# A change to a kernel

A Trainium2 kernel in Tile. Each change is traced through the code before it is run; then its result is given, and at the end why.

## The inputs

From the reference program:

~~~python
D_MODEL = 1024
BATCH = 1
SEQ = 1024
DEPTH = 2
CHUNK = 64
N_AB = (DEPTH + 1) // 2
N_C = DEPTH // 2
RMS_EPS = 1e-6
RG_WIDTH = D_MODEL
RG_BLOCKS = 16
RG_BLOCK = RG_WIDTH // RG_BLOCKS
RG_CONV = 4
RG_C = 8.0
HG_HEADS = 8
HG_DK = D_MODEL // HG_HEADS
HG_DV = D_MODEL // HG_HEADS
HG_KW = HG_HEADS * HG_DK
HG_VW = HG_HEADS * HG_DV
AB_SPLITS = (RG_WIDTH, RG_WIDTH, HG_KW, HG_KW, HG_VW, HG_VW)
AB_IN = sum(AB_SPLITS)
AB_OUT = RG_WIDTH + HG_VW
RW_HEAD = 64
RW_HEADS = D_MODEL // RW_HEAD
RW_WIDTH = RW_HEADS * RW_HEAD
RW_DECAY_LORA = 64
RW_AAA_LORA = 64
RW_GN_EPS = 64e-5
kernel_name = "hybrid_rglru_hgrn2_rwkv7_trunk"
_first_inputs = setup_inputs
_narrow_inputs = setup_inputs
~~~

The reference program's inputs, by name, type and shape:

~~~text
x: float32 [1, 1024, 1024]
pre_norm: float32 [2, 1024]
post_norm: float32 [2, 1024]
ab_w_in: float32 [1, 1024, 6144]
ab_w_out: float32 [1, 2048, 1024]
rg_conv_w: float32 [1, 4, 1024]
rg_conv_b: float32 [1, 1024]
rg_w_a: float32 [1, 16, 64, 64]
rg_b_a: float32 [1, 1024]
rg_w_x: float32 [1, 16, 64, 64]
rg_b_x: float32 [1, 1024]
rg_lambda: float32 [1, 1024]
hg_lower_bounds: float32 [3, 1024]
hg_out_norm: float32 [1, 128]
rw_mu: float32 [1, 6, 1024]
rw_w_in: float32 [1, 4, 1024, 1024]
rw_w_out: float32 [1, 1024, 1024]
rw_w0: float32 [1, 1024]
rw_w1: float32 [1, 1024, 64]
rw_w2: float32 [1, 64, 1024]
rw_a0: float32 [1, 1024]
rw_a1: float32 [1, 1024, 64]
rw_a2: float32 [1, 64, 1024]
rw_k_k: float32 [1, 1024]
rw_k_a: float32 [1, 1024]
rw_r_k: float32 [1, 16, 64]
rw_ln_w: float32 [1, 1024]
rw_ln_b: float32 [1, 1024]
~~~

## The kernel

This version passes the check below. Parts that the changes do not touch are left out, as marked.

~~~python
from contextlib import ExitStack
import concourse.bass as bass
import concourse.tile as tile
from concourse import mybir
from concourse.masks import make_identity
F32 = mybir.dt.float32
F32R = mybir.dt.float32r
U8 = mybir.dt.uint8
AF = mybir.ActivationFunctionType
ALU = mybir.AluOpType
AX = mybir.AxisListType
PSUM = bass.MemoryType.PSUM
DRAM = bass.MemoryType.DRAM
P = 128
S = 1024
D = 1024
KT = D // P
HALF = 512
# ... lines 19 to 21 left out
VECS = ["pre0", "pre1", "cw0", "cw1", "cw2", "cw3", "cb", "ba", "bx", "lam", "lb0", "lb1", "lb2",
        "mu0", "mu1", "mu2", "mu3", "mu4", "mu5", "w0", "a0", "kk", "ka", "rk"]
VIDX = {n: i * KT for i, n in enumerate(VECS)}
NV = len(VECS) * KT
class Net:
    def __init__(self, tc, ctx, a, out):
        self.tc, self.nc, self.ctx, self.a, self.out = tc, tc.nc, ctx, a, out
        self.const = ctx.enter_context(tc.tile_pool(name="const", bufs=1))
        self.dram = ctx.enter_context(tc.tile_pool(name="dram", bufs=1, space=DRAM))
# ... lines 31 to 36 stand in the diff
    def run(self, until=9):
        self.layer0()
        if until == 0:
            self.psx.close()
            return
        self.u1ctx = ExitStack()
        self.u1pool = self.u1ctx.enter_context(self.pool("u1", KT, side="right"))
        self.earlyx = ExitStack()
        self.early = self.earlyx.enter_context(self.pool("early", KT, side="right"))
        self.layer1_consts()
        with ExitStack() as cx:
            self.out0(cx)
        if until == 1:
            self.u1ctx.close()
# ... lines 51 to 61 stand in the diff
        nc, c = self.nc, self.const
        self.ident = c.tile([P, P], F32, name="ident")
        make_identity(nc, self.ident)
        self.vec = c.tile([P, NV], F32, name="vec")
        nc.sync.dma_start(out=self.vec, in_=self.a["vec"])
        self.mhalf = c.tile([P, 64], F32, name="mhalf")
# ... lines 68 to 73 left out
    def mask_from(self, pool, tmp, name, shape, conds):
# ... lines 75 to 83 left out
        for pat, base, cm in conds:
            nc.gpsimd.affine_select(out=view, in_=view, pattern=pat, compare_op=ALU.is_ge, fill=0.0,
                                    base=base, channel_multiplier=cm)
# ... lines 87 to 89 left out
    def weights(self, cx, name, units, bufs):
        self.wp = cx.enter_context(self.pool(name, bufs))
        self.order, self.ahead = list(units), None
    def load_unit(self):
        nc, i = self.nc, self.order.pop(0)
        parts = []
        for h in range(2):
            w = self.wp.tile([P, 1024], F32, name="w", bufs=2)
            nc.gpsimd.dma_start(out=w, in_=self.a["W"][i, :, h * 1024:(h + 1) * 1024])
            hi = self.wp.tile([P, 1024], F32R, name="wh")
            nc.scalar.copy(hi, w)
            lo = self.wp.tile([P, 1024], F32R, name="wl")
            nc.gpsimd.tensor_sub(lo, w, hi.bitcast(F32))
            parts.append((hi, lo))
        return parts
    def unit(self):
        w = self.ahead or self.load_unit()
        self.ahead = self.load_unit() if self.order else None
        return w
    def split(self, x, hi, lo, eng=None):
        self.nc.scalar.copy(hi, x)
        (eng or self.nc.vector).tensor_sub(lo, x, hi.bitcast(F32))
    def dense_t2(self, w, e, uh, ul, th):
        nc = self.nc
        ps = self.psd.tile([P, HALF], F32, name="mm")
        for k in range(KT):
            wh, wl = w[k // 4]
            c = k % 4 * 256 + e * P
            a, b = uh[th][k], ul[th][k]
            nc.tensor.matmul(ps, lhsT=wh[:, c:c + P], rhs=a, start=(k == 0), stop=False)
            nc.tensor.matmul(ps, lhsT=wh[:, c:c + P], rhs=b, start=False, stop=False)
            nc.tensor.matmul(ps, lhsT=wl[:, c:c + P], rhs=a, start=False, stop=(k == KT - 1))
            if k % 4 == 3:
                yield
        return ps
    def dense_t(self, *args):
        g = self.dense_t2(*args)
        try:
            while True:
                next(g)
        except StopIteration as e:
# ... lines 131 to 137 stand in the diff
            c = slice(k % 4 * 256, (k % 4 + 1) * 256)
            h, l = w[k // 4][0][:, c], w[k // 4][1][:, c]
            nc.tensor.matmul(ps, lhsT=a, rhs=h, start=(k == 0), stop=False)
            nc.tensor.matmul(ps, lhsT=a, rhs=l, start=False, stop=False)
            nc.tensor.matmul(ps, lhsT=b, rhs=h, start=False, stop=(k == KT - 1))
        return ps
# ... lines 144 to 159 left out
    def norm_rows(self, pool, x, sq):
# ... lines 161 to 163 left out
        return self.rstd(pool, ss, 1, 1.0 / D, EPS)
    def layer0(self):
        tc, nc, a = self.tc, self.nc, self.a
        with ExitStack() as cx:
            self.weights(cx, "wp0", [b + j for j in range(4) for b in (16, 20, 8, 12)]
                         + [b + j for j in range(4) for b in (0, 4)], 6)
            up = cx.enter_context(self.pool("u0", 2))
            u3 = lambda n: [up.tile([P, KT, HALF], F32R, name=n) for _ in range(2)]
            uh3, ul3 = u3("uh"), u3("ul")
            uh, ul = ([[t[:, k, :] for k in range(KT)] for t in u] for u in (uh3, ul3))
            with ExitStack() as c2:
                xp = c2.enter_context(self.pool("xp", 3))
                gain = xp.tile([P, D], F32, name="gain", bufs=1)
                for tt in range(8):
                    x = xp.tile([P, D], F32, name="x")
                    nc.sync.dma_start(out=x, in_=a["x"][tt * P:(tt + 1) * P, :])
                    if tt == 0:
                        nc.sync.dma_start(out=gain, in_=a["rows"][2:3, :].broadcast_to([P, D]))
                    sq = xp.tile([P, D], F32, name="sq", bufs=2)
                    r = self.norm_rows(xp, x, sq)
                    nc.vector.scalar_tensor_tensor(x, x, r, gain, ALU.mult, ALU.mult)
                    th, sl = tt // 4, slice(tt % 4 * P, (tt % 4 + 1) * P)
                    for kh in range(2):
                        ps = self.pss.tile([P, 4, P], F32, name="sm")
# ... lines 188 to 190 left out
                        ks = slice(kh * 4, kh * 4 + 4)
                        self.split(ps, uh3[th][:, ks, sl], ul3[th][:, ks, sl])
            with ExitStack() as c2:
                self.hgrn(c2, uh, ul)
            with ExitStack() as c2:
                self.rglru(c2, uh, ul)
    def hgrn(self, cx, uh, ul):
        tc, nc, a = self.tc, self.nc, self.a
        c = cx.enter_context(self.pool("hgc", 1))
        big = cx.enter_context(self.pool("hgbig", 3))
        hp = cx.enter_context(self.pool("hg", 2))
        stp = cx.enter_context(self.pool("hgst", 4))
# ... lines 203 to 219 left out
        for b in (1, 2, 4, 8, 16):
# ... lines 221 to 224 left out
            nc.vector.tensor_copy(lev[b].rearrange("p (c n) -> p c n", c=4),
                                  m.rearrange("p (o n) -> p o n", o=1).broadcast_to([P, 4, 64]))
        trees = []
        def dense():
            for j in range(4):
                VG = []
                for name in ("V", "G"):
                    w = self.unit()
                    VG.append([big.tile([P, 4, 256], F32, name=name) for _ in range(2)])
                    for tt in range(8):
                        ps = self.dense_n(w, uh, ul, tt)
                        o = VG[-1][tt // 4][:, tt % 4, :]
                        if name == "V":
                            nc.vector.tensor_copy(o, ps)
                        else:
                            sg = hp.tile([P, 256], F32, name="sg")
                            nc.scalar.activation(sg, ps, AF.Sigmoid)
                            nc.vector.tensor_mul(o, ps, sg)
                        yield
                wq = self.unit()
                wf = self.unit()
                st = [None, None]
                for th in range(2):
                    tr = []
                    for hd in range(2):
                        hh = 2 * j + hd
                        pq = yield from self.dense_t2(wq, hd, uh, ul, th)
                        sg = hp.tile([P, HALF], F32, name="sgq")
                        nc.scalar.activation(sg, pq, AF.Sigmoid)
                        Q = hp.tile([P, HALF], F32, name="Q", bufs=4)
                        nc.vector.tensor_mul(Q, pq, sg)
                        pf = yield from self.dense_t2(wf, hd, uh, ul, th)
                        F = hp.tile([P, HALF], F32, name="F", bufs=4)
                        nc.scalar.activation(F, pf, AF.Sigmoid)
# ... lines 259 to 265 left out
        for _ in dense():
# ... lines 267 to 271 left out
    def advance(gens):
        try:
            next(gens[0])
        except StopIteration:
            gens.pop(0)
    def hgrn_half(self, hp, stp, th, tr, st, diag, lev):
        nc = self.nc
        ST, tot = [], []
        for Q, F, K, V, G, row in tr:
            S_ = hp.tile([P, 4, P], F32, name="ST", bufs=4)
            nc.gpsimd.memset(S_, 0.0)
            ps = self.pss.tile([P, 4, P], F32, name="sm")
# ... lines 284 to 295 left out
                ps = self.pss.tile([P, 4, 64], F32, name="sm")
# ... lines 297 to 329 left out
        for i, (Q, F, K, V, G, row) in enumerate(tr):
            ps = self.pss.tile([P, 4, P], F32, name="sm")
# ... lines 332 to 335 left out
            pz = self.pss.tile([P, 4, P], F32, name="sm")
            for c in range(4):
                nc.tensor.matmul(pz[:, c, :], lhsT=KN[:, c, :], rhs=V[:, c, :], start=True, stop=True)
            po = self.pss.tile([P, 4, P], F32, name="sm")
# ... lines 340 to 361 left out
            ps = self.pss.tile([P, 4, P], F32, name="sm")
# ... lines 363 to 419 left out
                        ps = self.pss.tile([P, HALF], F32, name="sm")
# ... lines 421 to 453 left out
    def out0(self, cx):
# ... lines 455 to 461 left out
        mp = cx.enter_context(self.pool("mg", 16))
        rp = cx.enter_context(self.pool("rows", 1))
        self.mt = rp
        post = rp.tile([P, D], F32, name="post", bufs=1)
        nc.sync.dma_start(out=post, in_=a["rows"][0:1, :].broadcast_to([P, D]))
        for th in range(2):
# ... lines 468 to 476 left out
            Y = [rp.tile([P, D], F32, name="Y", bufs=4) for _ in range(4)]
            for dh in range(2):
                ps = [self.psd.tile([P, HALF], F32, name="mm") for _ in range(4)]
# ... lines 480 to 491 left out
                for t4 in range(4):
                    nc.scalar.copy(Y[t4][:, dh * HALF:(dh + 1) * HALF], ps[t4])
            for t4 in range(4):
                tt = th * 4 + t4
                y = Y[t4]
                x = rp.tile([P, D], F32, name="xr")
                nc.sync.dma_start(out=x, in_=a["x"][tt * P:(tt + 1) * P, :])
                sq = rp.tile([P, D], F32, name="sq1")
                r = self.norm_rows(rp, y, sq)
                nc.vector.scalar_tensor_tensor(y, y, r, post, ALU.mult, ALU.mult)
                nc.vector.tensor_add(y, y, x)
                nc.sync.dma_start(out=self.x1d[tt * P:(tt + 1) * P, :], in_=y)
                r = self.norm_rows(rp, y, sq)
                nc.vector.tensor_scalar(y, y, r, None, ALU.mult)
            for k in range(KT):
                ps = self.pss.tile([P, HALF], F32, name="sm")
                for t4 in range(4):
                    nc.tensor.transpose(ps[:, t4 * P:(t4 + 1) * P], Y[t4][:, k * P:(k + 1) * P], self.ident)
                o = 1 + th * HALF
                nc.scalar.mul(self.ut[k][:, o:o + HALF], ps, self.v("pre1", k))
            if th == 0:
                self.rmix = self.mixes(self.early, 0, 0)
# ... lines 514 to 519 left out
    def mixes(self, mp, p, th, eng=None):
        hi = [mp.tile([P, HALF], F32R, name=f"xh{th}") for _ in range(KT)]
        lo = [mp.tile([P, HALF], F32R, name=f"xl{th}") for _ in range(KT)]
        for k in range(KT):
            m = self.mt.tile([P, HALF], F32, name="mix", bufs=2)
            self.mix(p, k, th, m)
            self.split(m, hi[k], lo[k], eng)
        return hi, lo
    def layer1_consts(self):
        nc, c = self.nc, self.const
        self.egc = c.tile([P, 16, KT], F32, name="egc")
        self.bon = c.tile([P, 8, 2, KT], F32, name="bon")
# ... lines 532 to 540 left out
    def layer1_proj(self):
        tc, nc, a = self.tc, self.nc, self.a
        dt = lambda n, s: self.dram.tile(s, F32, name=n)
# ... lines 544 to 547 left out
        self.a12d = dt("a12d", [16, 2, 32, KT, 32])
        self.xb = dt("xb", [8, 64, 16, 48])
        self.ytd = dt("ytd", [16, P, HALF])
        self.vd = dt("vd", [S, D])
        self.vbd = dt("vbd", [S, D])
        self.gd = dt("gd", [S, D])
        both = lambda x, y: ((x[0], y[0]), (x[1], y[1]))
        with ExitStack() as cx:
            self.weights(cx, "wp2", range(32, 48), 4)
            mp = cx.enter_context(self.pool("mx", KT))
            with ExitStack() as c2:
                lp = c2.enter_context(self.pool("lora", 1))
                l2 = lp.tile([P, D], F32, name="l2")
                nc.sync.dma_start(out=l2, in_=a["lora2"])
                LT = lp.tile([P, S], F32, name="LT")
                with ExitStack() as c3:
                    self.mt = c3.enter_context(self.pool("mt", 2))
                    l1 = self.mt.tile([P, KT, P], F32, name="l1", bufs=1)
                    nc.sync.dma_start(out=l1, in_=a["lora1"])
                    hi, lo = both(self.rmix, self.mixes(mp, 0, 1))
                    def receptance(w, j, th):
                        for e2 in range(2):
                            ps = self.dense_t(w, e2, hi, lo, th)
                            o = self.mt.tile([P, HALF], F32, name="r")
                            nc.scalar.copy(o, ps)
                            nc.sync.dma_start(out=self.rd[2 * j + e2, :, th * HALF:(th + 1) * HALF], in_=o)
                    w = [self.unit(), self.unit()]
# ... lines 575 to 577 left out
                    k0 = self.mixes(mp, 1, 0)
                    for th in range(2):
                        sl = slice(th * HALF, (th + 1) * HALF)
                        ps = [self.pss.tile([P, HALF], F32, name="sm") for _ in range(2)]
                        for k in range(KT):
                            for i in range(2):
                                r = slice(i * 64, (i + 1) * 64)
                                m = self.mt.tile([P, HALF], F32, name="mix")
# ... lines 586 to 589 left out
                        nc.scalar.copy(LT[64:128, sl], ps[1][64:128, :])
                    for j in (2, 3):
                        w = self.unit()
                        for th in range(2):
                            receptance(w, j, th)
                    hi, lo = both(k0, self.mixes(mp, 1, 1))
                self.psx.close()
                self.earlyx.close()
                with ExitStack() as c3:
                    kp = c3.enter_context(self.pool("kp", 2))
                    self.sel = kp.tile([P, 2], F32, name="sel", bufs=1)
# ... lines 601 to 603 left out
                    rks = kp.tile([P, KT, 2], F32, name="rks", bufs=1)
                    nc.vector.memset(rks, 0.0)
                    rk = self.vec[:, VIDX["rk"]:VIDX["rk"] + KT]
                    nc.vector.tensor_copy(rks[0:64, :, 0], rk[0:64, :])
                    nc.vector.tensor_copy(rks[64:128, :, 1], rk[64:128, :])
                    cst = kp.tile([P, 8, 64], F32, name="cst", bufs=1)
                    nc.gpsimd.memset(cst, 1.0)
                    nc.gpsimd.memset(cst[:, :, 0:1], 0.0)
                    self.rks, self.cst, self.LT, self.l2 = rks, cst, LT, l2
# ... lines 613 to 618 stand in the diff
                            for e2 in range(2):
                                e = 2 * j + e2
                                pk = self.dense_t(w, e2, hi, lo, th)
# ... lines 622 to 679 stand in the diff
        sl = slice(th * HALF, (th + 1) * HALF)
        cs = slice(th * 8, (th + 1) * 8)
        es = slice(e * P, (e + 1) * P)
        t = lambda n, **kw: kp.tile([P, HALF], F32, name=n, **kw)
        c3 = lambda x: x.rearrange("p (c t) -> p c t", t=64)
        pw = self.pss.tile([P, HALF], F32, name="l")
        nc.tensor.matmul(pw, lhsT=l2[0:64, es], rhs=LT[0:64, sl], start=True, stop=True)
        pa = self.pss.tile([P, HALF], F32, name="l")
# ... lines 688 to 694 left out
        pn = self.pss.tile([P, 4, 2], F32, name="n")
# ... lines 696 to 703 left out
        rn = kp.tile([P, 4, 2], F32, name="rn")
        nc.vector.tensor_scalar(rn, pn, 1e-24, None, ALU.max)
        nc.vector.reciprocal(rn, rn)
        E1 = kp.tile([P, 8, 65], F32, name="E1")
# ... lines 708 to 711 left out
        yield
        pr = self.pss.tile([P, HALF], F32, name="n")
        for q in range(4):
            for h in range(2):
                nc.tensor.matmul(pr[64 * h:64 * h + 64, q * P:(q + 1) * P],
                                 lhsT=rn[:, q, h:h + 1].broadcast_to([P, 64]), rhs=self.ident, start=True, stop=True)
# ... lines 718 to 720 left out
        AR = kp.tile([P, 8, P], F32, name="AR", bufs=3)
# ... lines 722 to 724 left out
        nc.gpsimd.tensor_copy(self.egc[:, cs, e], E1[:, :, 64])
# ... lines 726 to 729 left out
        yield
        pb = self.pss.tile([P, 4, 2], F32, name="s")
        for q in range(4):
            nc.tensor.matmul(pb[:, q, :], lhsT=RK[:, q * P:(q + 1) * P], rhs=rks[:, e, :], start=True, stop=True)
        ps = self.pss.tile([P, 8, 64], F32, name="s")
        for c in range(8):
            for h in range(2):
                hs = slice(64 * h, 64 * h + 64)
                nc.tensor.matmul(ps[hs, c, :], lhsT=c3(BT)[hs, c, :], rhs=AR[hs, c, 0:64], start=True, stop=True)
        nc.vector.tensor_copy(self.bon[:, th * 4:(th + 1) * 4, :, e], pb)
        AB = kp.tile([P, 8, 64], F32, name="AB")
        nc.scalar.copy(AB, ps)
        nc.sync.dma_start(out=self.ard[cs, :, e, :].rearrange("c p t -> p c t"), in_=AR)
        for x, o in ((BT, (0, 64)), (KTt, (64, 0))):
            for h in range(2):
                hs = slice(64 * h, 64 * h + 64)
                nc.sync.dma_start(out=self.bkd[cs, hs, e, o[h]:o[h] + 64].rearrange("c p t -> p c t"), in_=c3(x)[hs])
        for h in range(2):
            for i in range(2):
                o = 64 * h + 32 * i
                nc.sync.dma_start(out=self.abd[cs, i * 16 + h * 8 + e].rearrange("c s t -> s c t"),
                                  in_=AB[o:o + 32, :, 32 * i:32 * i + 32])
            nc.sync.dma_start(out=self.a12d[cs, h, :, e, :].rearrange("c s t -> s c t"),
# ... lines 753 to 759 stand in the diff
        nc.gpsimd.memset(self.YI, 0.0)
        for d in range(2):
            for r in range(8):
# ... lines 763 to 774 stand in the diff
            return bass.AP(t.tensor, t.offset + off, [list(t.ap[0])] + dims)
        yield
        def solve(yo, nk, ao):
            for i in range(1, 16):
                n = i + 1
                kd = [[16, nk]] if nk > 1 else []
                k0 = [[0, nk]] if nk > 1 else []
                pr = fv(PR, 0, ([[8 * n, nk]] if nk > 1 else []) + [[n, 8], [1, n]])
                nc.vector.tensor_mul(pr, fv(YP, yo, kd + [[48, 8], [1, n]]),
                                     fv(BL, ao + i, k0 + [[0, 8], [32, n]]))
                yield
                nc.vector.tensor_reduce(fv(YP, yo + i, kd + [[48, 8]]), pr, AX.X, ALU.add)
                yield
        yield from solve(0, 1, 0)
        for q in range(4):
            pr = fv(PR, 0, [[256, 2], [16, 16], [1, 16]])
            nc.vector.tensor_mul(pr, fv(YP, q * 96, [[48, 2], [0, 16], [1, 16]]),
                                 fv(BL, 16, [[0, 2], [1, 16], [32, 16]]))
            yield
            nc.vector.tensor_reduce(YP[:, 2 * q:2 * q + 2, 16:32], pr, AX.X, ALU.add)
            yield
# ... lines 796 to 898 stand in the diff
                for h in range(2):
                    hs = slice(64 * h, 64 * h + 64)
                    nc.tensor.matmul(ps[h][:, q, :], lhsT=BK[hs, eg * 4 + q, :], rhs=GM[hs, h, eg * 4 + q, :],
                                     start=True, stop=True)
            for h in range(2):
                es = slice(eg * 4, eg * 4 + 4)
# ... lines 905 to 923 stand in the diff
        pv = lambda ps: ps.rearrange("p (e v) -> p e v", v=64)
# ... lines 925 to 962 stand in the diff
            hs = slice(64 * h, 64 * h + 64)
            src = (slice(ch * 64, (ch + 1) * 64), slice(h * HALF, (h + 1) * HALF))
            nc.sync.dma_start(out=V[hs], in_=self.vbd[src])
            nc.sync.dma_start(out=G[hs], in_=self.gd[src])
        nc.gpsimd.tensor_add(V, V, self.lnb)
        nc.gpsimd.tensor_mul(V, V, G)
        nc.gpsimd.tensor_mul(G, G, self.lnw)
        m = gp.tile([P, KT], F32, name="m8")
# ... lines 971 to 973 left out
        sq = gp.tile([P, HALF], F32, name="sq2", bufs=1)
        nc.scalar.activation(sq, y, AF.Square)
        va = gp.tile([P, KT], F32, name="va")
        nc.vector.tensor_reduce(va, g3(sq), AX.X, ALU.add)
        r = self.rstd2(gp, va, KT, 1.0 / 64, GN_EPS)
# ... lines 979 to 1020 stand in the diff
    w_in = f["ab_w_in"][0].reshape(KT, P, 24, 256).transpose(2, 1, 0, 3).reshape(24, P, 2048)
    w_out0 = f["ab_w_out"][0].reshape(4, 4, P, 2, 512).transpose(0, 3, 2, 1, 4).reshape(8, P, 2048)
    rw = f["rw_w_in"][0]
    vg = rw[2:].reshape(2, D, KT, 2, 64).transpose(0, 1, 3, 2, 4).reshape(2, D, D)
    rw = np.concatenate([rw[:2], vg], axis=0)
    rw = rw.reshape(4, KT, P, 4, 256).transpose(0, 3, 2, 1, 4).reshape(16, P, 2048)
    w_out1 = f["rw_w_out"][0].reshape(4, 2, 2, 64, D).transpose(0, 2, 1, 3, 4).reshape(D, D)
    w_out1 = w_out1.reshape(2, 4, P, 2, 512).transpose(0, 3, 2, 1, 4).reshape(4, P, 2048)
    W = np.concatenate([w_in, w_out0, rw, w_out1], axis=0)
    src = {"pre0": f["pre_norm"][0], "pre1": f["pre_norm"][1], "cb": f["rg_conv_b"][0], "ba": f["rg_b_a"][0],
# ... lines 1031 to 1041 left out
    rows = np.concatenate([f["post_norm"], f["pre_norm"][:1]])
    ln = np.stack([f["rw_ln_w"][0], f["rw_ln_b"][0]]).reshape(2, KT, 2, 64).transpose(0, 2, 1, 3).reshape(2, 2, HALF)
    arrays = {"x": f["x"][0], "W": W, "vec": vec, "gnorm": f["hg_out_norm"][0].reshape(P, 1),
              "rg_w_a": f["rg_w_a"][0], "rg_w_x": f["rg_w_x"][0], "lora1": lora1, "lora2": lora2, "rows": rows, "ln": ln}
    return {k: np.ascontiguousarray(v) for k, v in arrays.items()}
def kernel(**inputs):
    import concourse.bacc as bacc
    from concourse.bass_utils import run_bass_kernel_spmd
# ... lines 1050 to 1055 left out
    out = nc.dram_tensor("out_0", (S, D), F32, kind="ExternalOutput").ap()
    with tile.TileContext(nc) as tc:
        with ExitStack() as ctx:
            Net(tc, ctx, aps, out).run()
    r = run_bass_kernel_spmd(nc, [arrays], core_ids=[0])
    return r.results[0]["out_0"].reshape(1, S, D)
~~~

## The check

Each version is built for the chip and then run in the instruction-level simulator with its race detector on. The run must end, and the outputs must be finite and agree with the reference within bounds. A version can fail by a data race, a semaphore race, a deadlock, NaN or inf, wrong values, a read of memory that it has not written, or a refusal by the build. The simulator fills memory that was never written with NaN and refuses most reads of bytes that still belong to an earlier tile. Tile gives a tile its slot at its first write; tiles of one tag take their slots in the order in which the code first writes them, while other ready work may be reordered; a deadlock over slots is found when the kernel is built.

## Change 1, to the kernel above

~~~diff
--- before.py
+++ after.py
@@ -31,6 +31,7 @@
         self.psx = ExitStack()
         self.psd = self.psx.enter_context(self.pool("psd", 4, space=PSUM))
         self.pss = self.psx.enter_context(self.pool("pss", 4, space=PSUM))
+        self.dps = lambda: self.psd.tile([P, HALF], F32, name="mm")
         self.consts()
         self.mgd = self.dram.tile([2 * KT, P, S], F32, name="mgd")
         self.x1d = self.dram.tile([S, D], F32, name="x1d")
@@ -51,11 +52,6 @@
             self.psx.close()
             return
         self.layer1_proj()
-        self.psx.close()
-        if until == 2:
-            return
-        self.psb = self.ctx.enter_context(self.pool("psb", 1, space=PSUM))
-        self.layer1_chain()
     def pool(self, name, bufs, **kw):
         return self.tc.tile_pool(name=name, bufs=bufs, reuse_waits="tile", **kw)
     def consts(self):
@@ -131,7 +127,7 @@
             return e.value
     def dense_n(self, w, uh, ul, tt):
         nc = self.nc
-        ps = self.psd.tile([P, HALF], F32, name="mm")[:, 0:256]
+        ps = self.dps()[:, 0:256]
         sl = slice(tt % 4 * P, (tt % 4 + 1) * P)
         for k in range(KT):
             a, b = uh[tt // 4][k][:, sl], ul[tt // 4][k][:, sl]
@@ -613,6 +609,7 @@
                     self.psd = c3.enter_context(self.pool("psd2", 2, space=PSUM))
                     self.pss = c3.enter_context(self.pool("pss2", 2, space=PSUM))
                     run = []
+                    advance = lambda: [g for g in run if next(g, True) is None]
                     for j in range(4):
                         w = self.unit()
                         for th in range(2):
@@ -622,58 +619,135 @@
                                 R = kp.tile([P, HALF], F32, name="R", bufs=3)
                                 nc.sync.dma_start(out=R, in_=self.rd[e, :, th * HALF:(th + 1) * HALF])
                                 run.append(self.prep(kp, e, th, pk, R))
-                                run = [g for g in run if next(g, True) is None]
-                    while run:
-                        run = [g for g in run if next(g, True) is None]
-            self.psx = ExitStack()
-            self.psd = self.psx.enter_context(self.pool("psd3", 4, space=PSUM))
-            self.pss = self.psx.enter_context(self.pool("pss3", 4, space=PSUM))
-            self.mt = cx.enter_context(self.pool("mt2", 3))
-            self.iv = cx.enter_context(self.pool("iv", 2))
-            self.invert_consts()
-            nxt = [self.mixes(mp, 2, th, nc.gpsimd) for th in range(2)]
-            for p in (2, 3):
-                hi, lo = both(*nxt)
-                for j in range(4):
-                    w = self.unit()
-                    cs = slice(j * 256, (j + 1) * 256)
-                    for tt in range(8):
-                        ps = self.dense_n(w, hi, lo, tt)
-                        rs = slice(tt * P, (tt + 1) * P)
-                        o = self.mt.tile([P, 256], F32, name="vg")
-                        if p == 2:
-                            nc.scalar.copy(o, ps)
-                            nc.sync.dma_start(out=self.vd[rs, cs], in_=o)
-                            vb = self.mt.tile([P, 256], F32, name="vb", bufs=2)
-                            g4 = lambda x: x.rearrange("p (g v) -> p g v", v=64)
-                            b = self.bon[:, tt, j // 2, (j % 2) * 4:(j % 2) * 4 + 4]
-                            nc.gpsimd.tensor_mul(g4(vb), g4(o),
-                                                 b.rearrange("p (g o) -> p g o", o=1).broadcast_to([P, 4, 64]))
-                            nc.sync.dma_start(out=self.vbd[rs, cs], in_=vb)
-                        else:
-                            nc.scalar.activation(o, ps, AF.Sigmoid)
-                            nc.vector.tensor_mul(o, ps, o)
-                            nc.sync.dma_start(out=self.gd[rs, cs], in_=o)
-                    if p == 2 and j == 3:
-                        nxt = [self.mixes(mp, 3, th, nc.gpsimd) for th in range(2)]
-                        self.u1ctx.close()
-                        self.wo = self.ctx.enter_context(self.pool("wo", 4, side="right"))
-                        self.W = []
-                    if p == 3 and j > 1:
-                        self.output_weights(46 + j)
-                    if j % 2 == 0:
-                        i = (p - 2) * 4 + j
-                        for _ in zip(self.invert(i), self.invert(i + 1)):
-                            pass
-    def output_weights(self, i):
-        nc = self.nc
-        for h in range(2):
-            w = self.wp.tile([P, 1024], F32, name="w", bufs=2)
-            nc.gpsimd.dma_start(out=w, in_=self.a["W"][i, :, h * 1024:(h + 1) * 1024])
-            hi = self.wo.tile([P, 1024], F32R, name="woh")
-            lo = self.wo.tile([P, 1024], F32R, name="wol")
-            self.split(w, hi, lo, nc.gpsimd)
-            self.W.append((hi, lo))
+                                run = advance()
+                    self.mt = kp
+                    v0 = self.mixes(mp, 2, 0)
+                    run = advance()
+                    run = advance()
+                    v1 = self.mixes(mp, 2, 1)
+                    run = advance()
+                    hi, lo = both(v0, v1)
+            self.chain_phase(cx, mp, hi, lo)
+    def vpiece(self, w, hi, lo, j, tt):
+        nc = self.nc
+        ps = self.dense_n(w, hi, lo, tt)
+        rs, cs = slice(tt * P, (tt + 1) * P), slice(j * 256, (j + 1) * 256)
+        o = self.mt.tile([P, 256], F32, name="vg", bufs=3)
+        nc.scalar.copy(o, ps)
+        nc.sync.dma_start(out=self.vd[rs, cs], in_=o)
+        vb = self.mt.tile([P, 256], F32, name="vb", bufs=2)
+        g4 = lambda x: x.rearrange("p (g v) -> p g v", v=64)
+        b = self.bon[:, tt, j // 2, (j % 2) * 4:(j % 2) * 4 + 4]
+        nc.gpsimd.tensor_mul(g4(vb), g4(o), b.rearrange("p (g o) -> p g o", o=1).broadcast_to([P, 4, 64]))
+        nc.sync.dma_start(out=self.vbd[rs, cs], in_=vb)
+    def gpiece(self, w, hi, lo, j, tt):
+        nc = self.nc
+        ps = self.dense_n(w, hi, lo, tt)
+        rs, cs = slice(tt * P, (tt + 1) * P), slice(j * 256, (j + 1) * 256)
+        o = self.mt.tile([P, 256], F32, name="vg", bufs=3)
+        nc.scalar.activation(o, ps, AF.Sigmoid)
+        nc.vector.tensor_mul(o, ps, o)
+        nc.sync.dma_start(out=self.gd[rs, cs], in_=o)
+    def chain_phase(self, cx, mp, hi, lo):
+        nc, a = self.nc, self.a
+        both = lambda x, y: ((x[0], y[0]), (x[1], y[1]))
+        self.mp = mp
+        self.psb = cx.enter_context(self.pool("psb", 1, space=PSUM))
+        self.nd = 0
+        def dps():
+            self.nd += 1
+            return self.bank("pd" if self.nd % 2 else "pe")
+        self.dps = dps
+        self.big = big = cx.enter_context(self.pool("cb", 1))
+        self.cc = [cx.enter_context(self.pool("cc0", 1))]
+        self.mt = cx.enter_context(self.pool("mt2", 2))
+        ivx = ExitStack()
+        self.iv = ivx.enter_context(self.pool("iv", 2))
+        self.invert_consts()
+        self.merges = []
+        self.solves = [self.solve_pairs(i) for i in (0, 2, 4, 6)]
+        self.SV, self.YTc, self.G, self.Y, self.yd = {}, {}, {}, {}, self.dram.tile([16, P, HALF], F32, name="yd")
+        for j in range(4):
+            w = self.unit()
+            for tt in range(8):
+                self.vpiece(w, hi, lo, j, tt)
+                self.background(4)
+                if j == 3 and tt == 4:
+                    g0 = self.mixes(mp, 3, 0, nc.gpsimd)
+        g1 = self.mixes(mp, 3, 1, nc.gpsimd)
+        self.u1ctx.close()
+        self.cc.append(cx.enter_context(self.pool("cc1", 1, side="right")))
+        hi, lo = both(g0, g1)
+        self.chain_consts()
+        self.values(0)
+        nc.gpsimd.memset(self.SV[0][0:64, 0], 0.0)
+        nc.gpsimd.memset(self.SV[0][64:128, 1], 0.0)
+        for _ in self.gram(0):
+            pass
+        self.dps = lambda: self.bank("po")
+        def gates():
+            for j in range(4):
+                w = self.unit()
+                for tt in range(8):
+                    self.gpiece(w, hi, lo, j, tt)
+                    yield
+        def output():
+            for tt in range(8):
+                yield from self.project(tt)
+        self.fill = gates()
+        for ch in range(16):
+            if ch == 9:
+                while self.solves or self.merges:
+                    self.background(8)
+                ivx.close()
+                self.gp = cx.enter_context(self.pool("gp", 2))
+                self.output_consts()
+                self.output_weights()
+                for c in range(2):
+                    self.norm(c)
+                    self.turn(c)
+                self.fill = output()
+            if ch + 1 < 16:
+                self.values(ch + 1)
+                gr = self.gram(ch + 1)
+            else:
+                gr = iter(())
+            for stage in self.chain(ch):
+                self.background(4)
+                next(gr, None)
+                if ch > 0:
+                    next(self.fill, None)
+            for _ in gr:
+                pass
+        self.norm(15)
+        self.turn(15)
+        for _ in self.fill:
+            pass
+    def background(self, n):
+        for _ in range(n):
+            if not self.solves:
+                break
+            if next(self.solves[0], True) is not None:
+                self.solves.pop(0)
+        if self.merges and next(self.merges[0], True) is not None:
+            self.merges.pop(0)
+    def solve_pairs(self, i):
+        for _ in zip(self.invert(i), self.invert(i + 1)):
+            yield
+        self.merges += [self.merge(ch) for ch in range(2 * i, 2 * i + 4)]
+    def output_weights(self):
+        nc = self.nc
+        self.W = {}
+        for dh in range(2):
+            for kg in range(2):
+                for h in range(2):
+                    w = self.wp.tile([P, 1024], F32, name="w", bufs=2)
+                    nc.gpsimd.dma_start(out=w, in_=self.a["W"][48 + kg * 2 + dh, :, h * 1024:(h + 1) * 1024])
+                    for q in range(2):
+                        hi = self.mp.tile([P, HALF], F32R, name=f"xh{dh}")
+                        lo = self.mp.tile([P, HALF], F32R, name=f"xl{dh}")
+                        self.split(w[:, q * HALF:(q + 1) * HALF], hi, lo, nc.gpsimd)
+                        self.W[kg * 4 + h * 2 + q, dh] = hi, lo
     def prep(self, kp, e, th, pk, R):
         nc = self.nc
         LT, l2, rks, cst = self.LT, self.l2, self.rks, self.cst
@@ -753,7 +827,7 @@
                               in_=AB[64 * h:64 * h + 32, :, 32:64])
     def invert_consts(self):
         nc, iv = self.nc, self.iv
-        self.YT = [iv.tile([P, KT, 64], F32, name=f"YT{i}", bufs=1) for i in range(4)]
+        self.YT = [iv.tile([P, KT, 64], F32, name=f"YT{i}", bufs=1) for i in range(2)]
         for t in self.YT:
             nc.gpsimd.memset(t, 0.0)
         self.YI = iv.tile([P, 8, 48], F32, name="YI", bufs=1)
@@ -763,12 +837,12 @@
                 nc.gpsimd.memset(self.YI[64 * d:64 * d + 64, r, 8 * d + r:48:32], 1.0)
     def invert(self, cp):
         nc, iv = self.nc, self.iv
-        BL = iv.tile([P, 1024], F32, name="BL", bufs=4)
+        BL = iv.tile([P, 1024], F32, name="BL")
         for d in range(2):
             nc.sync.dma_start(out=BL[64 * d:64 * d + 64],
                               in_=self.abd[2 * cp:2 * cp + 2].rearrange("c m s t -> (c m) (s t)"))
         nc.gpsimd.memset(BL[:, 0:1024:33], 1.0)
-        YP = iv.tile([P, 8, 48], F32, name="YP", bufs=3)
+        YP = iv.tile([P, 8, 48], F32, name="YP")
         nc.gpsimd.tensor_copy(YP, self.YI)
         PR = iv.tile([P, 512], F32, name="PR")
         def fv(t, off, dims):
@@ -796,103 +870,89 @@
         yield from solve(16, 2, 528)
         for d in range(2):
             nc.sync.dma_start(out=self.xb[cp, :, 8 * d:8 * d + 8, :], in_=YP[64 * d:64 * d + 64])
-        for c in range(2):
-            ch = 2 * cp + c
-            YT = self.YT[ch % 4]
-            for i in range(2):
-                for h in range(2):
-                    m = c * 32 + i * 16 + h * 8
-                    xv = self.xb[cp, m:m + 8].rearrange("e r t -> r e t")
-                    o = 64 * h + 32 * i
-                    nc.sync.dma_start(out=YT[o:o + 16, :, 32 * i:32 * i + 32], in_=xv[:, :, 0:32])
-                    nc.sync.dma_start(out=YT[o + 16:o + 32, :, 32 * i + 16:32 * i + 32], in_=xv[:, :, 32:48])
-            A12 = iv.tile([P, KT, 32], F32, name="A12", bufs=2)
+    def merge(self, ch):
+        nc, iv, cp = self.nc, self.iv, ch // 2
+        YT = self.YT[ch % 2]
+        for i in range(2):
             for h in range(2):
-                nc.sync.dma_start(out=A12[64 * h:64 * h + 32], in_=self.a12d[ch, h])
-            X1 = iv.tile([P, KT, 32], F32, name="X1", bufs=2)
-            F = iv.tile([P, KT, 32], F32, name="F", bufs=2)
-            nc.vector.transpose(X1.rearrange("p e t -> p (e t)"), YT[:, :, 0:32])
-            ps = self.pss.tile([P, KT, 64], F32, name="sm")
-            for e in range(KT):
-                for h in range(2):
-                    r, r2 = slice(64 * h, 64 * h + 32), slice(64 * h + 32, 64 * h + 64)
-                    nc.tensor.matmul(ps[r2, e, 0:32], lhsT=A12[r, e, :], rhs=X1[r, e, :], start=True, stop=True)
+                m = ch % 2 * 32 + i * 16 + h * 8
+                xv = self.xb[cp, m:m + 8].rearrange("e r t -> r e t")
+                o = 64 * h + 32 * i
+                nc.sync.dma_start(out=YT[o:o + 16, :, 32 * i:32 * i + 32], in_=xv[:, :, 0:32])
+                nc.sync.dma_start(out=YT[o + 16:o + 32, :, 32 * i + 16:32 * i + 32], in_=xv[:, :, 32:48])
+        A12 = iv.tile([P, KT, 32], F32, name="A12", bufs=1)
+        for h in range(2):
+            nc.sync.dma_start(out=A12[64 * h:64 * h + 32], in_=self.a12d[ch, h])
+        yield
+        X1 = iv.tile([P, KT, 32], F32, name="X1", bufs=1)
+        F = iv.tile([P, KT, 32], F32, name="F", bufs=1)
+        nc.vector.transpose(X1.rearrange("p e t -> p (e t)"), YT[:, :, 0:32])
+        yield
+        ps = self.bank("pi").rearrange("p (e t) -> p e t", t=64)
+        for e in range(KT):
             for h in range(2):
-                r2 = slice(64 * h + 32, 64 * h + 64)
-                nc.scalar.copy(F[r2], ps[r2, :, 0:32])
-            ps = self.pss.tile([P, KT, 64], F32, name="sm")
-            for e in range(KT):
-                for h in range(2):
-                    r, r2 = slice(64 * h, 64 * h + 32), slice(64 * h + 32, 64 * h + 64)
-                    nc.tensor.matmul(ps[r, e, 0:32], lhsT=F[r2, e, :], rhs=YT[r2, e, 32:64], start=True, stop=True)
+                r, r2 = slice(64 * h, 64 * h + 32), slice(64 * h + 32, 64 * h + 64)
+                nc.tensor.matmul(ps[r2, e, 0:32], lhsT=A12[r, e, :], rhs=X1[r, e, :], start=True, stop=True)
+        for h in range(2):
+            r2 = slice(64 * h + 32, 64 * h + 64)
+            nc.scalar.copy(F[r2], ps[r2, :, 0:32])
+        yield
+        ps = self.bank("pi").rearrange("p (e t) -> p e t", t=64)
+        for e in range(KT):
             for h in range(2):
-                r = slice(64 * h, 64 * h + 32)
-                nc.scalar.copy(YT[r, :, 32:64], ps[r, :, 0:32])
-            nc.sync.dma_start(out=self.ytd[ch], in_=YT.rearrange("p e t -> p (e t)"))
-        yield
-    def layer1_chain(self):
-        tc, nc, a = self.tc, self.nc, self.a
-        with ExitStack() as cx:
-            big = cx.enter_context(self.pool("cb", 1))
-            self.cc = cx.enter_context(self.pool("cc", 2))
-            self.gp = cx.enter_context(self.pool("gp", 2))
-            gm = big.tile([P, P], F32, name="gm")
-            for lo_, base in ((0, 0), (64, 64)):
-                m = big.tile([P, P], F32, name="mask_g")
-                mv = m.rearrange("p (a b) -> p a b", b=64)
-                nc.gpsimd.memset(m, 1.0)
-                nc.gpsimd.affine_select(out=mv, in_=mv, pattern=[[1, 2], [1, 64]], compare_op=ALU.is_ge, fill=0.0,
-                                        base=base - 1, channel_multiplier=-1)
-                nc.vector.tensor_copy(gm[lo_:lo_ + 64, :], m[lo_:lo_ + 64, :])
-            self.gm = gm
-            rows = []
-            for i in range(2):
-                r = big.tile([P, HALF], F32, name=f"ln{i}")
-                for h in range(2):
-                    nc.sync.dma_start(out=r[64 * h:64 * h + 64], in_=a["ln"][i, h:h + 1, :].broadcast_to([64, HALF]))
-                rows.append(r)
-            self.lnw, self.lnb = rows
-            self.post = big.tile([P, D], F32, name="post1")
-            nc.sync.dma_start(out=self.post, in_=a["rows"][1:2, :].broadcast_to([P, D]))
-            self.SV, self.YTc = {}, {}
-            self.values(0)
-            nc.gpsimd.memset(self.SV[0][0:64, 0], 0.0)
-            nc.gpsimd.memset(self.SV[0][64:128, 1], 0.0)
-            info = {0: self.gram(0)}
-            self.wo = cx.enter_context(self.pool("wo2", 4))
-            self.wp = cx.enter_context(self.pool("wr4", 2))
-            for i in (50, 51):
-                self.output_weights(i)
-            for ch in range(16):
-                if ch + 1 < 16:
-                    self.values(ch + 1)
-                y = self.chain(ch, info.pop(ch))
-                if ch + 1 < 16:
-                    info[ch + 1] = self.gram(ch + 1)
-                self.outp(ch, y)
-    BANKS = {"pg": ("g", 2), "pt": ("t", 1), "pq": ("t", 1), "pc": ("c", 2), "py": ("y", 1), "po": ("o", 2)}
+                r, r2 = slice(64 * h, 64 * h + 32), slice(64 * h + 32, 64 * h + 64)
+                nc.tensor.matmul(ps[r, e, 0:32], lhsT=F[r2, e, :], rhs=YT[r2, e, 32:64], start=True, stop=True)
+        for h in range(2):
+            r = slice(64 * h, 64 * h + 32)
+            nc.scalar.copy(YT[r, :, 32:64], ps[r, :, 0:32])
+        nc.sync.dma_start(out=self.ytd[ch], in_=YT.rearrange("p e t -> p (e t)"))
+    def chain_consts(self):
+        nc, big = self.nc, self.big
+        gm = big.tile([P, P], F32, name="gm")
+        for lo_, base in ((0, 0), (64, 64)):
+            m = big.tile([P, P], F32, name="mask_g")
+            mv = m.rearrange("p (a b) -> p a b", b=64)
+            nc.gpsimd.memset(m, 1.0)
+            nc.gpsimd.affine_select(out=mv, in_=mv, pattern=[[1, 2], [1, 64]], compare_op=ALU.is_ge, fill=0.0,
+                                    base=base - 1, channel_multiplier=-1)
+            nc.vector.tensor_copy(gm[lo_:lo_ + 64, :], m[lo_:lo_ + 64, :])
+        self.gm = gm
+    def output_consts(self):
+        nc, a = self.nc, self.a
+        rows = []
+        for i in range(2):
+            r = self.gp.tile([P, HALF], F32, name=f"ln{i}", bufs=1)
+            for h in range(2):
+                nc.sync.dma_start(out=r[64 * h:64 * h + 64], in_=a["ln"][i, h:h + 1, :].broadcast_to([64, HALF]))
+            rows.append(r)
+        self.lnw, self.lnb = rows
+        self.post = self.gp.tile([P, D], F32, name="post1", bufs=1)
+        nc.sync.dma_start(out=self.post, in_=a["rows"][1:2, :].broadcast_to([P, D]))
+    BANKS = {"pg": ("g", 2), "pt": ("t", 1), "pq": ("t", 1), "pi": ("t", 1), "pc": ("c", 2), "py": ("y", 1),
+             "po": ("o", 2), "pd": ("o", 2), "pe": ("g", 2)}
     def bank(self, name):
         tag, n = self.BANKS[name]
         return self.psb.tile([P, HALF], F32, name=name, tag=tag, bufs=n)
     def values(self, ch):
         nc = self.nc
-        SV = self.SV[ch] = self.cc.tile([P, 2, KT, 64], F32, name="SV")
+        SV = self.SV[ch] = self.cc[ch % 2].tile([P, 2, KT, 64], F32, name="SV")
         for h in range(2):
             o = 64 - 64 * h
             nc.sync.dma_start(out=SV[o:o + 64, h].rearrange("p e v -> p (e v)"),
                               in_=self.vd[ch * 64:(ch + 1) * 64, h * HALF:(h + 1) * HALF])
-        YT = self.YTc[ch] = self.cc.tile([P, KT, 64], F32, name="YTc")
+        YT = self.YTc[ch] = self.cc[ch % 2].tile([P, KT, 64], F32, name="YTc")
         nc.sync.dma_start(out=YT.rearrange("p e t -> p (e t)"), in_=self.ytd[ch])
     def gram(self, ch):
         nc = self.nc
-        GM = self.cc.tile([P, 2, KT, P], F32, name="GM")
+        GM = self.cc[ch % 2].tile([P, 2, KT, P], F32, name="GM")
         for h in range(2):
             hs = slice(64 * h, 64 * h + 64)
             nc.sync.dma_start(out=GM[hs, h], in_=self.ard[ch, hs])
-        BK = self.cc.tile([P, KT, P], F32, name="BK", bufs=1)
+        BK = self.big.tile([P, KT, P], F32, name="BK")
         nc.sync.dma_start(out=BK, in_=self.bkd[ch])
-        RB = self.cc.tile([P, KT, 64], F32, name="RB")
+        RB = self.cc[ch % 2].tile([P, KT, 64], F32, name="RB")
         bc = lambda x, n: x.rearrange("p (o t) -> p o t", o=1).broadcast_to([n, 4, x.shape[-1]])
+        yield
         for eg in range(2):
             ps = [self.bank("pg").rearrange("p (q t) -> p q t", t=P) for _ in range(2)]
             for q in range(4):
@@ -905,19 +965,20 @@
                 b, k = slice(64 * h, 64 * h + 64), slice(64 - 64 * h, 128 - 64 * h)
                 nc.vector.tensor_mul(GM[k, h, es, :], ps[h][k], bc(self.gm[k, :], 64))
                 nc.vector.tensor_mul(RB[b, es, :], ps[h][b, :, 64:128], bc(self.gm[b, 64:128], 64))
-        BS = self.cc.tile([P, KT, P], F32, name="BS", bufs=1)
+            yield
+        BS = self.big.tile([P, KT, P], F32, name="BS")
         eg_ = self.egc[:, ch, :].rearrange("p (e o) -> p e o", o=1).broadcast_to([P, KT, P])
         nc.gpsimd.tensor_mul(BS, BK, eg_)
-        NK = self.cc.tile([P, KT, P], F32, name="NK")
+        NK = self.cc[ch % 2].tile([P, KT, P], F32, name="NK")
         for eg in range(2):
             ps = self.bank("pt").rearrange("p (q t) -> p q t", t=P)
             for q in range(4):
                 nc.tensor.transpose(ps[:, q, :], BS[:, eg * 4 + q, :], self.ident)
             nc.scalar.copy(NK[:, eg * 4:eg * 4 + 4, :], ps)
-        return GM, RB, NK
-    def chain(self, ch, info):
-        nc = self.nc
-        GM, RB, NK = info
+        self.G[ch] = GM, RB, NK
+    def chain(self, ch):
+        nc = self.nc
+        GM, RB, NK = self.G.pop(ch)
         SV, YT = self.SV.pop(ch), self.YTc.pop(ch)
         H = [slice(0, 64), slice(64, 128)]
         eh = [(e, h) for e in range(KT) for h in range(2)]
@@ -925,38 +986,44 @@
         ps = pv(self.bank("pc"))
         for e, h in eh:
             nc.tensor.matmul(ps[H[h], e, :], lhsT=GM[:, h, e, 0:64], rhs=SV[:, h, e, :], start=True, stop=True)
-        B = self.cc.tile([P, KT, 64], F32, name="B")
+        B = self.cc[ch % 2].tile([P, KT, 64], F32, name="B")
         nc.scalar.copy(B, ps)
         py = pv(self.bank("py"))
         for e, h in eh:
             nc.tensor.matmul(py[H[h], e, :], lhsT=GM[:, h, e, 64:128], rhs=SV[:, h, e, :], start=(e == 0), stop=False,
                              skip_group_check=True)
         if ch < 15:
-            se = self.cc.tile([P, KT, 64], F32, name="se")
+            se = self.cc[ch % 2].tile([P, KT, 64], F32, name="se")
             for h in range(2):
                 eg = self.egc[H[h], ch, :].rearrange("p (e o) -> p e o", o=1).broadcast_to([64, KT, 64])
                 nc.gpsimd.tensor_mul(se[H[h]], SV[H[h], h], eg)
+        yield
         ps = pv(self.bank("pc"))
         for e, h in eh:
             nc.tensor.matmul(ps[H[h], e, :], lhsT=YT[H[h], e, :], rhs=B[H[h], e, :], start=True, stop=True)
         for h in range(2):
             (nc.scalar.copy if h else nc.vector.tensor_copy)(SV[H[h], h], ps[H[h]])
+        yield
         if ch < 15:
             ps = pv(self.bank("pc"))
             for e, h in eh:
                 nc.tensor.matmul(ps[H[h], e, :], lhsT=NK[:, e, H[h]], rhs=SV[:, h, e, :], start=True, stop=True)
             for h in range(2):
                 nc.vector.tensor_add(self.SV[ch + 1][H[h], h], ps[H[h]], se[H[h]])
+        yield
         for e, h in eh:
             nc.tensor.matmul(py[H[h], e, :], lhsT=RB[H[h], e, :], rhs=SV[H[h], h, e, :], start=False, stop=(e == KT - 1),
                              skip_group_check=True)
-        y = self.gp.tile([P, HALF], F32, name="y")
+        y = self.cc[ch % 2].tile([P, HALF], F32, name="B")
         nc.scalar.copy(y, py.rearrange("p e v -> p (e v)"))
-        return y
-    def outp(self, ch, y):
+        nc.sync.dma_start(out=self.yd[ch], in_=y)
+        yield
+    def norm(self, ch):
         nc, gp = self.nc, self.gp
         g3 = lambda x: x.rearrange("p (g v) -> p g v", v=64)
         bc = lambda x: x.rearrange("p (g o) -> p g o", o=1).broadcast_to([P, KT, 64])
+        y = gp.tile([P, HALF], F32, name="yn")
+        nc.sync.dma_start(out=y, in_=self.yd[ch])
         V = gp.tile([P, HALF], F32, name="V1")
         G = gp.tile([P, HALF], F32, name="G1")
         for h in range(2):
@@ -979,42 +1046,53 @@
         nc.gpsimd.tensor_mul(g3(G), g3(G), bc(r))
         nc.vector.tensor_mul(y, y, G)
         nc.vector.tensor_add(y, y, V)
-        p = ch % 2
+        self.Y[ch] = y
+    def turn(self, ch):
+        nc, y, p = self.nc, self.Y.pop(ch), ch % 2
         if p == 0:
-            self.yh = gp.tile([P, KT, P], F32R, name="yh")
-            self.yl = gp.tile([P, KT, P], F32R, name="yl")
+            self.yh = self.wp.tile([P, KT, P], F32R, name="yh", tag="wh")
+            self.yl = self.wp.tile([P, KT, P], F32R, name="yl", tag="wl")
         ps = self.bank("pq")
         for q in range(4):
             nc.tensor.transpose(ps[:, q * P:(q + 1) * P], y[:, q * P:(q + 1) * P], self.ident)
         T = slice(64 * p, 64 * p + 64)
         self.split(ps.rearrange("p (k t) -> p k t", t=64), self.yh[:, :, T], self.yl[:, :, T])
-        if p == 0:
-            return
-        tt = ch // 2
+    def project(self, tt):
+        nc, gp = self.nc, self.gp
         sl = slice(tt * P, (tt + 1) * P)
         yh, yl = self.yh, self.yl
         ss = gp.tile([P, 2], F32, name="ss2")
-        o = gp.tile([P, D], F32, name="o", bufs=1)
-        x1 = gp.tile([P, D], F32, name="x1", bufs=1)
+        o = self.wp.tile([P, D], F32, name="o", tag="wh")
+        x1 = self.wp.tile([P, D], F32, name="x1", tag="wl")
         nc.sync.dma_start(out=x1, in_=self.x1d[sl, :])
         for dh in range(2):
             ds = slice(dh * HALF, (dh + 1) * HALF)
             po = self.bank("po")
             for k in range(KT):
-                wh, wl = self.W[((k // 4) * 2 + dh) * 2 + k % 4 // 2]
-                h, l = wh[:, (k % 2) * 512:(k % 2 + 1) * 512], wl[:, (k % 2) * 512:(k % 2 + 1) * 512]
+                h, l = self.W[k, dh]
                 nc.tensor.matmul(po, lhsT=yh[:, k, :], rhs=h, start=(k == 0), stop=False)
                 nc.tensor.matmul(po, lhsT=yh[:, k, :], rhs=l, start=False, stop=False)
                 nc.tensor.matmul(po, lhsT=yl[:, k, :], rhs=h, start=False, stop=(k == KT - 1))
+                if k == 3:
+                    if tt < 7 and (tt, dh) != (6, 1):
+                        self.norm(2 * tt + 2 + dh)
+                    yield
             nc.scalar.copy(o[:, ds], po)
             sq = gp.tile([P, HALF], F32, name="sq2", bufs=1)
             nc.scalar.activation(sq, o[:, ds], AF.Square, accum_out=ss[:, dh:dh + 1])
+            if dh == 0:
+                yield
         s1 = gp.tile([P, 1], F32, name="s1")
         nc.vector.tensor_add(s1, ss[:, 0:1], ss[:, 1:2])
         r = self.rstd2(gp, s1, 1, 1.0 / D, EPS)
         nc.vector.scalar_tensor_tensor(o, o, r, self.post, ALU.mult, ALU.mult)
         nc.vector.tensor_add(x1, x1, o)
         nc.sync.dma_start(out=self.out[sl, :], in_=x1)
+        if tt < 7:
+            self.turn(2 * tt + 2)
+            if tt < 6:
+                self.turn(2 * tt + 3)
+        yield
 def pack(inputs):
     import numpy as np
     f = {k: np.asarray(v) for k, v in inputs.items()}
~~~

### Trace

1. The hunks, in order.
 - `self.dps` is a factory for `mm` tiles of `self.psd`.
 - `run` loses `psb` and `layer1_chain`.
 - `dense_n` takes `self.dps()`.
 - The key loop gets an `advance` lambda, with `mixes(mp, 2, ·)` between its steps.
 - `vpiece`, `gpiece`, `chain_phase`, `background` and `solve_pairs` are new, and `output_weights` is rewritten.
 - `YT` goes from 4 tiles to 2, `BL` from 4 slots to 2, `YP` from 3 to 2.
 - `invert` is cut after the `xb` stores, and the rest becomes `merge(ch)`.
 - Constants are split into `chain_consts` and `output_consts`; `BANKS` gains `pi`, `pd`, `pe`; `cc` becomes `cc0`/`cc1`.
 - `gram` and `chain` become generators, and y goes through DRAM `yd`.
 - `outp` becomes `norm`, `turn`, `project`.

2. Does `advance` see the current list? It closes over the name `run`, and each assignment rebinds that name. The last `prep` has had one `next` at loop end. The printed body has yields after `E1` and after `egc`, so it needs two more, and three follow. Lines 688 to 694 are left out and may hold one more yield; three would still be enough.

3. PSUM banks. `psx` is closed before the key phase, and `psd2`/`pss2` leave with `c3`. `psb` then holds g 2, t 1, c 2, y 1, o 2, which is 8 of 8. `dense_n` takes `pd` (tag o) or `pe` (tag g) in the value phase, then `po`. `merge` takes `pi` in tag t, one bank, and each use is copied out before the next. `py` stays open over stages in tag y alone. No shared open group appears.

4. `mixes(mp, 3, 0)` at j=3, tt=4: do later pieces still read `xh0`? Pieces tt=5..7 read `uh[tt // 4]`, index 1, so `xh1`. The last read of `xh0` came at tt=3. `g1` follows tt=7, and `u1ctx.close()` follows that. This order holds.

5. Units. `range(32, 48)` gives 32-35 receptance, 36-39 key, 40-43 value, 44-47 gate. `gates()` has 4·8 = 32 pieces. `chain` has 4 yields, and `next(self.fill, None)` runs for ch 1..8, so 8·4 = 32 calls. All of `gd` is written when ch==9 replaces `fill`, with none to spare.

6. Space in the value phase, printed tiles, bytes per partition.
 - `mx`: 4·8·2048 = 65536.
 - `wp2`: (2+4+4)·4096 = 40960.
 - `u1`, if 8 tiles of about 1025 floats: about 32800.
 - `cc0`: SV 4096, YTc 2048, GM 8192, RB 2048, NK 4096, B 2048, se 2048 = 24576.
 - `cb`: 4096+4096+512+512 = 9216.
 - `mt2`: mix 4096, vg 3072, vb 2048 = 9216.
 - `iv`: YT 4096, YI 1536, BL 8192, YP 3072, PR 4096, A12+X1+F 3072 = 24064.
 - Constants, printed: ident 512, vec 768, mhalf 256, egc 512, bon 512 = 2560.
 
 The sum is about 208900 against about 212992 (208 KiB). About 4 KiB remains, and some constants are unprinted. It fits on the printed lines. Later `cc1` (24576) sits where `u1` was. `gp` (yn, V1, G1 at 4096 each, sq2 2048, ln 4096, post1 4096, plus small tiles) is about 22.5 KiB in place of `iv`.

7. Yields in the new `invert`: one before the solves, 30 in `solve(0, 1, 0)`, 8 in the q loop, 30 in `solve(16, 2, 528)`, so 69. After the 69th come only the two `nc.sync.dma_start(out=self.xb[cp, ...], in_=YP[...])`, and then the function ends. The old function ended with a bare `yield` after everything; that line is removed.

8. How does `solve_pairs` drive it? `for _ in zip(self.invert(i), self.invert(i + 1)): yield`. For i=0, 69 rounds advance both. In round 70 `zip` calls `next` on `invert(0)`, which issues the `xb[0]` stores and raises StopIteration. `zip` stops there without calling `next` on `invert(1)`, which stays suspended at its 69th yield, after its last `tensor_reduce`. Does another line resume it? No: `zip` owns the only reference. So `xb[1]` is never stored. The same holds for i=2, 4, 6: `xb[3]`, `xb[5]` and `xb[7]` stay unwritten. With the old trailing yield both generators had finished their work before the stop.

9. Who reads `xb[1]`? `self.merges += [self.merge(ch) for ch in range(2 * i, 2 * i + 4)]` gives ch 0..3, and `cp = ch // 2` gives cp=1 for ch 2 and 3. `merge(2)` runs `xv = self.xb[cp, m:m + 8]` and a DMA into `YT[0]`. Of `xb`, only cp=0 bytes exist; `self.xb` is one DRAM tile, and no slot wait blocks the build. The bytes read were never written and carry the NaN fill.

10. When? `background(4)` after each of the 32 value pieces makes round 70 fall in call 18. `merge(0)` takes calls 18-21, `merge(1)` 22-25, `merge(2)` starts at call 26. That is inside the value phase, before any chain step. The DMA is followed by `nc.vector.transpose(X1..., YT[:, :, 0:32])` and matmuls, whose results lead to `ytd[2]`, the state and the output.

11. Remaining places. `merge(4)` ends in ch 1 and `values(4)` comes at ch 3. Pair 3 ends at step 210, call 53, in ch 5; `values(8)` comes at ch 7. Pair 4 is drained at ch==9. The `ytd` order is otherwise good. The state `SV[ch + 1]` is filled by `values(ch + 1)` in the disjoint half before the add.

12. Weighing. The missing odd `xb` stores are a matter of Python generator order, so they are certain on every schedule. The tight space sum is the only earlier risk, and printed sizes fit. The forecast is a failure at the load of `xb[1]` by `merge(2)`: a read of never-written memory, which could also be reported as the NaN that it brings.

Verdict before the run: it reads memory that it has not written, or goes out of bounds (chance of passing: 3 in 100).

### Result

The version produced NaN or inf.

~~~text
NonfiniteError: xb_8338 has 4096 nan elements, 100%
~~~

## Trying a fix

Steps 8 and 9 found it: odd `xb[cp]` is never stored. The 4096 elements of `xb_8338`, all NaN, match one `xv[:, :, 0:32]` load in `merge`: 16 × 8 × 32. The removed trailing `yield` must return, after the stores, so that `zip` lets both generators reach them.

~~~diff
--- before.py
+++ after.py
@@ -871,4 +871,5 @@
         for d in range(2):
             nc.sync.dma_start(out=self.xb[cp, :, 8 * d:8 * d + 8, :], in_=YP[64 * d:64 * d + 64])
+        yield
     def merge(self, ch):
         nc, iv, cp = self.nc, self.iv, ch // 2
~~~

Round 70 now issues both stores, and round 71 ends the pair. Pairs end at steps 71, 142 and 213, in background calls 18, 36 and 54. `merge(4)` ends in call 39, before `values(4)` after call 44; `merge(8)` in call 57, before `values(8)` after call 60; `merge(9)` in call 61, before `values(9)` after call 64; what is left then drains at `ch == 9`. No tile is added. The later output phase, which the NaN stop hid, is the remaining risk. Chance of passing: 85 in 100.

The patched version passed the check.

The pass shows that one `yield` cures the fault: round 70 now issues both stores, and the printed code drives no other generator through `zip`. The later phases, hidden until now, also ran to correct outputs with one more step per pair. Nothing of the change is given up beyond that restored line, and no order beyond the missing stores is added. The patched version was not run on a chip.

## Why change 1 failed

The deciding rule is the order in which Python's `zip` advances, read from `for _ in zip(self.invert(i), self.invert(i + 1))`: when the first generator ends, the second is not resumed. Before the change, the trailing `yield` after the whole body protected these lines.

A chip would be harmed too: the code emits no store for `xb[1]`, `xb[3]`, `xb[5]` and `xb[7]`, so the merges that load them would use whatever bytes were there (not run).

The trace in hindsight. The forecast was right about the cause. The check reported NaN, which step 12 put second ("could also be reported as the NaN that it brings") behind a read of never-written memory. That `merge(2)` is the first reader follows from the code; the message names no chunk.

Steps 7 and 8 decided it, and both hold on a recount, as do call 18 for round 70 and call 26 for the start of `merge(2)`.

Step 2 allowed for one more `yield` in lines 688 to 694 only, though other lines of `prep` are left out too; the pass bears out that three calls were enough. Step 6 rests on a guessed `u1` size and unprinted constants. The build reached simulation, so the first result already settles the space doubt. The patched version's pass bears out the later orders of steps 5 and 11; pair 3 then ends at step 213, call 54, still in ch 5.

To carry over. When `zip` drives generators with side effects, check that each one has done its work within the rounds in which `zip` still resumes it. `zip` stops at the first exhausted generator and resumes no other after that, so with equal numbers of yields only the first generator runs the code after its last `yield`.
